# A change to a kernel

A Trainium2 kernel in Tile for eight cores. Each change is traced through the code before it is run; then its result is given, and at the end why.

## The inputs

From the reference program:

~~~python
D_MODEL = 1024
BATCH = 1
SEQ = 1024
DEPTH = 1
BRANCH_WIDTH = D_MODEL // 2
N_BRANCH = 3
FOX_HEAD_DIM = 64
FOX_HEADS = BRANCH_WIDTH // FOX_HEAD_DIM
FOX_BLOCK = 128
FOX_FORGET_BIAS = 2.0
ML_HEADS = 4
ML_DV = BRANCH_WIDTH // ML_HEADS
ML_DQK = ML_DV // 2
ML_CONV = 4
ML_CHUNK = 128
HG_HEADS = 4
HG_DV = BRANCH_WIDTH // HG_HEADS
HG_DK = 128
HG_CHUNK = 64
N_EXPERTS = 64
N_GROUPS = 8
TOPK_GROUPS = 4
TOP_K = 8
D_FF_EXPERT = D_MODEL // 4
D_FF_SHARED = D_MODEL // 4
ROUTE_SCALE = 2.5
MOE_BLOCK = 256
EPS = 1e-6
IN_SPLITS = (
    FOX_HEADS * FOX_HEAD_DIM, FOX_HEADS * FOX_HEAD_DIM, FOX_HEADS * FOX_HEAD_DIM, FOX_HEADS,
    2 * ML_HEADS * ML_DQK, ML_HEADS * ML_DV, ML_HEADS, ML_HEADS, ML_HEADS * ML_DV,
    HG_HEADS * HG_DK, HG_HEADS * HG_DK, HG_HEADS * HG_DV, HG_HEADS * HG_DV,
    N_BRANCH * D_MODEL,
)
kernel_name = "hybrid_fox_mlstm_hgrn2_moe_adaln"
~~~

The reference program's inputs, by name, type and shape, before any split over the cores:

~~~text
x: bfloat16 [1, 1024, 1024]
c: bfloat16 [1, 1024]
ada_w: bfloat16 [1, 1024, 6144]
ada_b: bfloat16 [1, 6144]
norm1_g: bfloat16 [1, 1024]
norm2_g: bfloat16 [1, 1024]
w_in: bfloat16 [1, 1024, 8208]
fox_bf: bfloat16 [1, 8]
fox_q_g: bfloat16 [1, 64]
fox_k_g: bfloat16 [1, 64]
mlstm_conv: bfloat16 [1, 4, 512]
mlstm_bi: bfloat16 [1, 4]
mlstm_bf: bfloat16 [1, 4]
mlstm_norm_g: bfloat16 [1, 512]
hgrn_lower_bounds: bfloat16 [1, 512]
hgrn_norm_g: bfloat16 [1, 512]
w_branch: bfloat16 [1, 3, 512, 1024]
w_out: bfloat16 [1, 1024, 1024]
router_w: bfloat16 [1, 1024, 64]
router_bias: bfloat16 [1, 64]
exp_w1: bfloat16 [1, 64, 1024, 256]
exp_w3: bfloat16 [1, 64, 1024, 256]
exp_w2: bfloat16 [1, 64, 256, 1024]
sh_w1: bfloat16 [1, 1024, 256]
sh_w3: bfloat16 [1, 1024, 256]
sh_w2: bfloat16 [1, 256, 1024]
~~~

## The kernel

This version passes the check below. Parts that the changes do not touch are left out, as marked.

~~~python
import contextlib
import numpy as np
import ml_dtypes
import concourse.bass as bass
import concourse.tile as tile
from concourse import mybir
from concourse.kernels.custom_comms.mesh import (
    tile_mesh_allgather_device,
    tile_mesh_alltoall_device,
    tile_mesh_reducescatter_device,
)
F32 = mybir.dt.float32
BF = mybir.dt.bfloat16
# ... lines 14 to 18 left out
OP = mybir.AluOpType
AX = mybir.AxisListType
RG = [list(range(8))]
EPS = 1e-6
NEG = -1e30
O_FQ, O_FK, O_FV, O_FF = 0, 512, 1024, 1536
O_MQ, O_MK, O_MV, O_MI, O_MF, O_MO = 1544, 1800, 2056, 2568, 2572, 2576
O_HF, O_HQ, O_HI, O_HG, O_G = 3088, 3600, 4112, 4624, 5136
# ... lines 27 to 30 left out
def _consts():
    s = np.arange(128)
    S, T = s[:, None], s[None, :]
# ... lines 34 to 46 left out
    neg = np.where(S > T, NEG, 0.0).astype(bf)
# ... lines 48 to 50 left out
    bd = np.zeros((128, 128), dtype=bf)
# ... lines 52 to 62 left out
def kernel(tc, ins, outs):
    nc = tc.nc
    out = outs[0]
    pid = nc.partition_id()
    C = {k: nc.inline_tensor(v, name="cst_" + k) for k, v in _consts().items()}
    V, A, T, G, S = nc.vector, nc.scalar, nc.tensor, nc.gpsimd, nc.sync
    def dma(o, i):
        S.dma_start(out=o, in_=i)
# ... lines 71 to 73 left out
    w_in = kp(ins["w_in"][0])
    es = contextlib.ExitStack()
    with es:
        cst = es.enter_context(tc.sbuf_pool(name="cst", bufs=1))
        per = es.enter_context(tc.sbuf_pool(name="per", bufs=1))
# ... lines 79 to 83 left out
        def psA(shape, dt=F32, name="pA"):
            return psp.tile(shape, dt, name=name, tag="A", bufs=4)
        def psS(shape, dt=F32, name="pS"):
            return psp.tile(shape, dt, name=name, tag="S", bufs=2)
# ... lines 88 to 92 left out
        head = hp.enter_context(tc.sbuf_pool(name="head", bufs=1))
        wk = hp.enter_context(tc.sbuf_pool(name="wk", bufs=2))
        xo = head.tile([128, 1024], BF, name="xo")
        dma(xo[:], x[bass.ds(pid * 128, 128), :])
        cond_b = cst.tile([128, 8], BF, name="cond_b")
        dma(cond_b[:], ins["c"][0].rearrange("(k p) -> p k", p=128))
        eyeb = ct("eyeb", [128, 128], BF)
        ada = kp(ins["ada_w"][0])
        adab_t = cst.tile([128, 6], BF, name="adab_t")
        adat = per.tile([128, 6, 8, 128], BF, name="adat", tag="AD")
        adaw = [adat[:, j] for j in range(6)]
        for j in range(2):
            dma(adaw[j], ada[:, :, bass.ds(pid * 128 + 1024 * j, 128)])
        dma(adab_t[:], ins["ada_b"][0].rearrange("(j c) -> c j", j=6)[bass.ds(pid * 128, 128), :])
        n1 = cst.tile([128, 8], BF, name="n1")
        dma(n1[:], ins["norm1_g"][0].rearrange("(k p) -> p k", p=128))
        eps = cst.tile([128, 1], F32, name="eps")
        V.memset(eps[:], EPS)
        one = cst.tile([128, 1], F32, name="one")
        V.memset(one[:], 1.0)
        onesb = cst.tile([128, 128], BF, name="onesb")
        V.memset(onesb[:], 1.0)
        onesf = cst.tile([128, 128], F32, name="onesf")
# ... lines 116 to 122 stand in the diff
        dma(wv[:, :, 449:450], w_in[:, :, bass.ds(pid // 2 + O_MI, 1)])
        dma(wv[:, :, 450:451], w_in[:, :, bass.ds(pid // 2 + O_MF, 1)])
        wq = wqg[:, 0:2048].rearrange("p (k c) -> p k c", k=8)
        dma(wq[:, :, 0:64], w_in[:, :, bass.ds(pid * 64 + O_FQ, 64)])
        dma(wq[:, :, 64:128], w_in[:, :, bass.ds(pid * 64 + O_FK, 64)])
        dma(wq[:, :, 128:192], w_in[:, :, bass.ds((pid // 2) * 64 + O_MQ, 64)])
        dma(wq[:, :, 192:256], w_in[:, :, bass.ds((pid // 2) * 64 + O_MK, 64)])
        wh = wqg[:, 2048:3072].rearrange("p (k c) -> p k c", k=8)
        dma(wh, w_in[:, :, bass.ds((pid // 2) * 128 + O_HQ, 128)])
        gb_b = cst.tile([128, 3], BF, name="gb_b")
        dma(gb_b[:, 0:1], ins["fox_bf"][0:1, bass.ds(pid, 1)].to_broadcast([128, 1]))
        dma(gb_b[:, 1:2], ins["mlstm_bi"][0:1, bass.ds(pid // 2, 1)].to_broadcast([128, 1]))
        dma(gb_b[:, 2:3], ins["mlstm_bf"][0:1, bass.ds(pid // 2, 1)].to_broadcast([128, 1]))
        fg_b = cst.tile([128, 1], BF, name="fg_b")
# ... lines 137 to 146 left out
        bd = ct("bd", [128, 128], BF)
        neg = ct("neg", [128, 128], BF)
# ... lines 149 to 155 left out
        for j in range(2, 6):
            dma(adaw[j], ada[:, :, bass.ds(pid * 128 + 1024 * j, 128)])
        n2 = cst.tile([128, 8], BF, name="n2")
# ... lines 159 to 161 left out
        rbias = per.tile([128, 64], BF, name="rbias")
        dma(rbias[:], ins["router_bias"][0:1, :].to_broadcast([128, 64]))
        iota = ct("iota", [128, 128], F16)
        tris = ct("tris", [128, 128], BF)
        moec = ct("moec", [128, 89], F32)
        wbr = per.tile([128, 12, 1024], BF, name="wbr", tag="big")
        for b in range(3):
            dma(wbr[:, b * 4:(b + 1) * 4, :], kp(ins["w_branch"][0, b]))
        zero = wk.tile([128, 1024], BF, name="zero", tag="t2", bufs=3)
        G.memset(zero[:], 0.0)
        dma(yd[:].rearrange("(a p) f -> p a f", p=128), zero[:].unsqueeze(1).to_broadcast([128, 9, 1024]))
        A.preload_act_table_set("natural_log_exp_and_others")
        actm = tc.manual_schedule(engines={mybir.EngineType.Activation})
        actm.__enter__()
        cs = cst.tile([128, 8], F32, name="cs")
        A.activation(cs[:], cond_b[:], AF.Exp, scale=-1.0)
        junk = wk.tile([128, 1024], BF, name="junk", bufs=1)
        ss = cst.tile([128, 1], F32, name="ss")
        A.activation(junk[:], xo[:], AF.Square, accum_out=ss[:])
        A.activation(ss[:], ss[:], AF.Ln, bias=eps[:], scale=1.0 / 1024)
        A.activation(ss[:], ss[:], AF.Exp, scale=-0.5)
        V.tensor_scalar(cs[:], cs[:], 1.0, None, OP.add)
        V.reciprocal(cs[:], cs[:])
        cond = cst.tile([128, 8], BF, name="cond")
# ... lines 186 to 192 stand in the diff
        V.tensor_copy(xs[:, 0:512].bitcast(BF), pt[:].rearrange("p a b -> p (a b)"))
        modown = cst.tile([128, 6], F32, name="modown")
        modB = cst.tile([128, 8, 4], F32, name="modB")
        def mods(js, dst):
            for i, j in enumerate(js):
                pm = psA([128, 1])
                for k in range(8):
                    T.matmul(pm[:], lhsT=adaw[j][:, k, :], rhs=cond[:, k:k + 1], start=(k == 0), stop=(k == 7))
                V.tensor_tensor(dst[:, i:i + 1], pm[:], adab_t[:, j:j + 1], OP.add)
        mods((0, 1), xs[:, 512:514])
        xg8 = head.tile([128, 8, 514], F32, name="xg8", tag="xE")
        tile_mesh_allgather_device(tc, xg8[:], xs[:], "R p f -> S p R f", replica_groups=RG)
        modA = xg8[:, :, 512:514]
        xnT = xg8[:, :, 0:512].bitcast(BF).rearrange("p r (k t) -> p r k t", k=8)
        a1 = cst.tile([128, 8], F32, name="a1")
        V.scalar_tensor_tensor(a1[:], modA[:, :, 1], 1.0, n1[:], OP.add, OP.mult)
        b1 = cst.tile([128, 8], F32, name="b1")
        V.tensor_copy(b1[:], modA[:, :, 0])
        hT = head.tile([128, 8, 1024], BF, name="hT", tag="hTX")
        for k in range(8):
            hk = hT[:, k, :].rearrange("p (r t) -> p r t", t=128)
            if k % 3 == 2:
                A.activation(hk, xnT[:, :, k, :], AF.Identity, bias=b1[:, k:k + 1], scale=a1[:, k:k + 1])
            else:
                V.tensor_scalar(hk, xnT[:, :, k, :], a1[:, k:k + 1], b1[:, k:k + 1], OP.mult, OP.add)
        def proj(w, c0, m, evac):
            for hf in range(2):
                p = psA([m, 512])
                for k in range(8):
                    T.matmul(p[:], lhsT=w[:, k, c0:c0 + m], rhs=hT[:, k, hf * 512:(hf + 1) * 512], start=(k == 0), stop=(k == 7))
                evac(slice(hf * 512, (hf + 1) * 512), p)
        vt = head.tile([128, 8, 3, 65], BF, name="vt")
        G.memset(vt[:, :, :, 64:65], 1.0)
        tk = head.tile([128, 8, 259], F32, name="tk", tag="tk")
        for t in range(8):
            p = psA([128, 451])
            for k in range(8):
                T.matmul(p[:], lhsT=hT[:, k, t * 128:(t + 1) * 128], rhs=wv[:, k, :], start=(k == 0), stop=(k == 7))
            V.tensor_copy(tk[:, t, :], p[:, 192:451])
# ... lines 232 to 237 stand in the diff
            A.activation(e, src, AF.Abs)
            A.activation(e, e, AF.Exp, scale=-1.0)
            A.activation(e, e, AF.Ln, bias=one[:])
            V.scalar_tensor_tensor(dst, src, 0.0, e, OP.min, OP.subtract)
        lfc = head.tile([128, 3, 8], F32, name="lfc")
# ... lines 243 to 245 left out
        eh = head.tile([128, 8, 128], F32, name="eh", tag="f4")
        logsig(lfh[:], tk[:, :, 128:256], eh[:])
        kt = head.tile([128, 8, 128], BF, name="kt")
        kd = head.tile([128, 8, 128], F32, name="kd", tag="f4")
        V.tensor_tensor(kd[:], lfh[:], tk[:, :, 128:256], OP.subtract)
        A.activation(kt[:], kd[:], AF.Exp)
        lpre = head.tile([128, 3, 8], F32, name="lpre")
        zer8 = cst.tile([128, 8], F32, name="zer8")
        V.memset(zer8[:], 0.0)
        V.memset(lpre[:], 0.0)
        for c_ in (0, 2):
            V.tensor_tensor_scan(lpre[:, c_, 1:8], lfc[:, c_, 0:7], zer8[:, 0:7], 0.0, OP.add, OP.add)
        pc = psA([128, 3, 8])
        T.matmul(pc[:].rearrange("p a b -> p (a b)"), lhsT=tri[:], rhs=lfc[:].rearrange("p a b -> p (a b)"), start=True, stop=False)
# ... lines 260 to 268 stand in the diff
        for j in range(3):
            V.tensor_copy(p3[:, :, j], r0[:])
            if j < 2:
                V.tensor_tensor(r0[:], r0[:], p3[:, :, j], OP.subtract)
        pr3 = psA([3, 8, 128], BF)
        for t in range(8):
            T.transpose(pr3[:, t, :], p3[:, t, :], eyeb[:])
        V.tensor_copy(kaug[64:67, :], pr3[:].rearrange("p a b -> p (a b)"))
        g = head.tile([128, 8], F32, name="g")
        V.tensor_tensor(g[:], zc[:, 1, :], cum[:, 2, :], OP.subtract)
        pg = psA([8, 128])
# ... lines 280 to 313 left out
        pgn = psA([24, 2, 128], BF)
        for j in range(2):
            T.transpose(pgn[:, j, :], gn3[:, j].rearrange("p a b -> p (a b)"), eyeb[:])
        gn = head.tile([24, 2, 128], BF, name="gn")
        V.tensor_copy(gn[:], pgn[:])
        ex = head.tile([128, 4, 8], F32, name="ex")
        V.tensor_tensor(ex[:, 0, :], nMc[:], cum[:, 2, :], OP.subtract)
# ... lines 321 to 327 stand in the diff
        E = head.tile([128, 9, 1024], BF, name="E", tag="xE")
        for t in range(8):
            pe = psS([128, 8, 128])
            for q4 in range(2):
                d = pe[:, q4 * 4:q4 * 4 + 4, :].rearrange("p a b -> p (a b)")
                bm = bmat[:, q4 * 4:q4 * 4 + 4, :].rearrange("p a b -> p (a b)")
                T.matmul(d, lhsT=lhi[:, t, :], rhs=bm, start=True, stop=True)
            A.activation(E[:, 0:8, t * 128:(t + 1) * 128], pe[:], AF.Exp)
        pe = psS([128, 8, 128])
        for t in range(8):
            T.matmul(pe[:, t, :], lhsT=lhi[:, t, :], rhs=bmat[:, 8, :], start=True, stop=True)
        A.activation(E[:, 8, :], pe[:].rearrange("p a b -> p (a b)"), AF.Exp)
        kh = head.tile([128, 1024], BF, name="kh")
        pk = psA([128, 8, 128], BF)
# ... lines 342 to 363 stand in the diff
        sg = wk.tile([128, 1024], BF, name="sg", tag="t2", bufs=3)
        osg = head.tile([128, 8, 2, 64], F32, name="osg")
        def ev_hq(sl, p):
            A.activation(sg[:, sl], p[:], AF.Sigmoid)
            V.tensor_tensor(qh[:, sl], p[:], sg[:, sl], OP.mult)
        proj(wh, 0, 128, ev_hq)
        proj(wq, 128, 128, lambda sl, p: V.tensor_copy(mpad[:, 8 + sl.start:8 + sl.stop], p[:]))
        cwd = head.tile([128, 4, 128], BF, name="cwd")
        cw = cst.tile([128, 4], F32, name="cw")
        G.tensor_copy(cw[:], cw_b[:])
        for j in range(4):
            G.tensor_scalar(cwd[:, j, :], eyeb[:], cw[:, j:j + 1], None, OP.mult)
        mqk = head.tile([128, 1024], BF, name="mqk")
        csg = wk.tile([128, 1024], BF, name="csg", tag="t2", bufs=3)
        for hf in range(2):
            sl = slice(hf * 512, (hf + 1) * 512)
            p = psA([128, 512])
            for j in range(4):
                T.matmul(p[:], lhsT=cwd[:, j, :], rhs=mpad[:, 5 + j + sl.start:5 + j + sl.stop], start=(j == 0), stop=(j == 3))
            A.activation(csg[:, sl], p[:], AF.Sigmoid)
            V.tensor_tensor(mqk[:, sl], p[:], csg[:, sl], OP.mult)
        mk = head.tile([64, 1024], BF, name="mk")
        dma(mk[:], mqk[64:128, :])
# ... lines 387 to 392 stand in the diff
                A.activation(gsnd[:, sl.start // 128:sl.stop // 128, i, :], p[:].rearrange("p (s t) -> p s t", t=128), AF.Sigmoid)
            proj(wgt, i * 128, 128, ev_g)
        gT = per.tile([128, 24, 128], BF, name="gT", tag="gT")
        tile_mesh_alltoall_device(tc, gT[:].rearrange("p (r i) t -> p r (i t)", i=3), gsnd[:].rearrange("p s i t -> p s (i t)"), replica_groups=RG)
        mods(range(2, 6), modown[:, 2:6])
        tile_mesh_allgather_device(tc, modB[:], modown[:, 2:6], "R p f -> S p R f", replica_groups=RG)
        a2 = cst.tile([128, 8], F32, name="a2")
        V.scalar_tensor_tensor(a2[:], modB[:, :, 2], 1.0, n2[:], OP.add, OP.mult)
        col3 = cst.tile([128, 3, 8], F32, name="col3")
        V.tensor_copy(col3[:, 0, :], a2[:])
        V.tensor_copy(col3[:, 1, :], modB[:, :, 1])
        V.tensor_copy(col3[:, 2, :], modB[:, :, 3])
        rT3 = cst.tile([8, 3, 128], F32, name="rT3")
# ... lines 406 to 410 left out
        rw = wk.tile([128, 8, 64], F32, name="rw", tag="t2", bufs=3)
        G.tensor_copy(rw[:], rw_b[:])
        pcr = psA([128, 64])
        for k in range(8):
            T.matmul(pcr[:], lhsT=modB[:, k, 1:2].to_broadcast([128, 128]), rhs=rw[:, k, :], start=(k == 0), stop=(k == 7))
        crow = per.tile([128, 64], F32, name="crow")
        V.tensor_copy(crow[:], pcr[:])
        rwa = per.tile([128, 8, 64], F32, name="rwa")
        G.tensor_tensor(rwa[:], rw[:], a2[:].unsqueeze(2).to_broadcast([128, 8, 64]), OP.mult)
        rows3 = per.tile([128, 3, 1024], F32, name="rows3", tag="AD")
        for j in range(3):
            dma(rows3[:, j, :], md[j:j + 1].rearrange("j r c -> j (r c)").to_broadcast([128, 1024]))
        a2row, sh2row, g2row = (rows3[:, j, :] for j in range(3))
# ... lines 424 to 445 stand in the diff
            pf.append(pfa[:, off:off + 1024 - 128 * j])
            off += 1024 - 128 * j
        for j in range(8):
            ps = psS([128, 1024])
            for c0 in range(j * 128, 1024, 128):
                i = c0 // 128
                d = ps[:, c0:c0 + 128]
                T.matmul(d, lhsT=kaug[:, j * 128:(j + 1) * 128], rhs=qaug[:, c0:c0 + 128], start=True, stop=False)
                T.matmul(d, lhsT=onesb[:], rhs=diag[:, i, :], start=False, stop=(i != j))
                if i == j:
                    T.matmul(d, lhsT=eyeb[:], rhs=negT[:], start=False, stop=True)
            A.activation(pf[j], ps[:, j * 128:], AF.Exp)
        for hf in range(2):
            po = psA([128, 4, 65])
            for i4 in range(4):
                i = hf * 4 + i4
                for j in range(i + 1):
# ... lines 463 to 475 stand in the diff
            T.matmul(pe[:, t, :], lhsT=gn[:, 0, :], rhs=oh24[:, t, :], start=True, stop=False)
            T.matmul(pe[:, t, :], lhsT=oh24[:, t, :], rhs=gn[:, 1, :], start=False, stop=False)
            T.matmul(pe[:, t, :], lhsT=eyeb[:], rhs=negT[:], start=False, stop=True)
        A.activation(wm, pe[:], AF.Exp)
        am = gs2[:, 1].rearrange("p (a b) -> p a b", a=8)
        ps = psS([128, 8, 128])
# ... lines 482 to 497 stand in the diff
            pin = psA([128, 4, 65])
            pit = psA([128, 4, 65])
            for i4 in range(4):
                t = hf * 4 + i4
                T.matmul(pin[:, i4, :], lhsT=am[:, t, :], rhs=vt[:, t, 1, :], start=True, stop=True)
                if t:
                    T.matmul(pit[:, i4, :], lhsT=mqk[0:64, t * 128:(t + 1) * 128], rhs=msb[t][:], start=True, stop=True)
            if hf == 0:
                V.tensor_copy(ym[:, 0, :], pin[:, 0, :])
                V.tensor_tensor(ym[:, 1:4, :], pit[:, 1:4, :], einter[:, 1:4].unsqueeze(2).to_broadcast([128, 3, 65]), OP.mult)
                V.tensor_tensor(ym[:, 1:4, :], ym[:, 1:4, :], pin[:, 1:4, :], OP.add)
            else:
                V.tensor_tensor(ym[:, hs_, :], pit[:], einter[:, hs_].unsqueeze(2).to_broadcast([128, 4, 65]), OP.mult)
                V.tensor_tensor(ym[:, hs_, :], ym[:, hs_, :], pin[:], OP.add)
        dn = head.tile([128, 8, 1], F32, name="dn")
        V.scalar_tensor_tensor(dn[:, :, 0], ym[:, :, 64], -1.0, ym[:, :, 64], OP.mult, OP.max)
        V.tensor_tensor(dn[:, :, 0], dn[:, :, 0], enm, OP.max)
        V.reciprocal(dn[:], dn[:])
        yv_ = ym[:, :, 0:64]
# ... lines 517 to 524 stand in the diff
        for i, h in enumerate(LEVELS):
# ... lines 526 to 531 stand in the diff
        G.memset(a32[:], 0.0)
        for li in range(6):
            ql, kl = (X[li + 2], X[li + 2]) if li < 5 else (qh[:], kh[:])
            ps = psA([128, 8, 32])
            for t in range(8):
                for b in range(4):
                    c0 = t * 128 + b * 32
                    T.matmul(ps[b * 32:(b + 1) * 32, t, :], lhsT=kl[:, c0:c0 + 32], rhs=ql[:, c0:c0 + 32], start=True, stop=True)
            V.copy_predicated(a32[:], masks[:, li:li + 1, :].to_broadcast([128, 8, 32]), ps[:])
        pb = psA([64, 8, 64])
        for t in range(8):
            T.matmul(pb[:, t, :], lhsT=X[0][:, t * 128:t * 128 + 64], rhs=X[0][:, t * 128 + 64:t * 128 + 128], start=True, stop=True)
        V.tensor_copy(at[0:64, :, 64:128], pb[:])
        pb = psA([128, 8, 32])
        for t in range(8):
            for b in (0, 64):
                c0 = t * 128 + b
                T.matmul(pb[b:b + 32, t, :], lhsT=X[1][:, c0:c0 + 32], rhs=X[1][:, c0 + 32:c0 + 64], start=True, stop=True)
        for b in (0, 64):
# ... lines 551 to 577 stand in the diff
            if t:
                T.matmul(po[:, t, :], lhsT=qa[:, t * 128:(t + 1) * 128], rhs=stbs[t][:], start=False, stop=True)
        yh = gs2[:, 2].bitcast(F32).rearrange("p (a b) -> p a b", a=8)
# ... lines 581 to 590 stand in the diff
            T.transpose(pt[:, k, :], xo[:, k * 128:(k + 1) * 128], eyeb[:])
        V.tensor_copy(xTo[:], pt[:])
        actm.__exit__(None, None, None)
        hp.close()
        moe = es.enter_context(tc.sbuf_pool(name="moe", bufs=1))
        mw = es.enter_context(tc.sbuf_pool(name="mw", bufs=2))
        w13 = moe.tile([128, 8, 8, 512], BF, name="w13")
        w2s = moe.tile([128, 8, 2, 1024], BF, name="w2s")
        def load_expert(g):
            for m, nm in enumerate(("exp_w1", "exp_w3")):
                dma(w13[:, g, :, m * 256:(m + 1) * 256], ins[nm][0].rearrange("e (k p) c -> p e k c", p=128)[:, bass.ds(pid + 8 * g, 1)].rearrange("p e k c -> p (e k) c"))
            dma(w2s[:, g], ins["exp_w2"][0].rearrange("e (k p) c -> p e k c", p=128)[:, bass.ds(pid + 8 * g, 1)].rearrange("p e k c -> p (e k) c"))
        big2 = per.tile([128, 12288], BF, name="big2", tag="big")
# ... lines 604 to 650 stand in the diff
            for i in range(4):
                r = hf * 4 + i
                for k in range(8):
                    T.matmul(p[:, i, :], lhsT=wout[:, k, r * 128:(r + 1) * 128], rhs=mgb[:, k, :], start=(k == 0), stop=(k == 7))
            for i in range(4):
                r = hf * 4 + i
                V.scalar_tensor_tensor(x1T[:, r, :], p[:, i, :], modB[:, r, 0:1], xTo[:, r, :], OP.mult, OP.add)
        xsq = ma[:, 2048:3072].rearrange("p (a b) -> p a b", a=8)
        A.activation(xsq, x1T, AF.Square)
        pl = psA([128, 64])
        for k in range(8):
            T.matmul(pl[:], lhsT=x1T[:, k, :], rhs=rwa[:, k, :], start=(k == 0), stop=(k == 7))
        pr = psA([128, 1])
# ... lines 664 to 700 left out
        wn = moe.tile([128, 8, 8], F16, name="wn")
        V.tensor_scalar(wn[:].rearrange("p c g -> p g c"), wsel[:].rearrange("p (g c) -> p g c", c=8), ws[:], 2.5, OP.mult, OP.mult)
        W = moe.tile([128, 8, 8], F16, name="W")
        tile_mesh_alltoall_device(tc, W[:], wn[:], replica_groups=RG)
        for hf in range(2):
            sl = slice(hf * 512, (hf + 1) * 512)
            V.scalar_tensor_tensor(h2f[:, sl], pxf[:, sl], rs2[:], a2row[:, sl], OP.mult, OP.mult)
            G.tensor_tensor(h2t[:, sl], h2f[:, sl], sh2row[:, sl], OP.add)
        A.copy(base[:], pxf)
        tile_mesh_allgather_device(tc, h2d[:], h2t[:], "R p f -> S (R p) f", replica_groups=RG)
        tok1, dco, e1, pad, bio = moec[:, 0:8], moec[:, 8:16], moec[:, 16:24], moec[:, 24:25], moec[:, 25:89]
        B8 = [128, 8, 8]
        M = moe.tile([128, 9, 8], BF, name="M")
# ... lines 714 to 724 stand in the diff
            T.matmul(pr[:, r + 1:9, :], lhsT=onesb[:], rhs=M[:, r:r + 1, :].to_broadcast([128, 8 - r, 8]), start=False, stop=(r == 7))
        ri = moe.tile([128, 8], I32, name="ri")
        V.tensor_scalar(ri[:], pr[:, 8, :], 127.0, None, OP.add)
        V.tensor_scalar(ri[:], ri[:], 7, None, OP.arith_shift_right)
        nx = moe.tile([128, 8], F32, name="nx")
        V.tensor_scalar(nx[:], ri[:], 1.0, 0.0, OP.subtract, OP.max)
        xe = moe.tile([128, 9], F32, name="xe")
        V.memset(xe[:], 0.0)
        zr = moe.tile([128, 8], F32, name="zr")
        V.memset(zr[:], 0.0)
        V.tensor_tensor_scan(xe[:, 1:9], nx[:], zr[:], 0.0, OP.add, OP.add)
        dd = moe.tile([128, 8], F32, name="dd")
        V.scalar_tensor_tensor(dd[:], xe[:, 0:8], 128.0, dco, OP.mult, OP.add)
# ... lines 738 to 792 left out
        def st_x(xg):
            pt = psA([128, 8, 128], BF)
# ... lines 795 to 808 left out
        def st_2(hid, wb):
            pt = psA([128, 2, 128], BF)
# ... lines 811 to 814 left out
            po = psS([128, 1024])
# ... lines 816 to 820 left out
        po = st_2(hs, lambda i, hf: sw2[:, i, hf * 512:(hf + 1) * 512])
        shr = ma[:, 0:2048].bitcast(F32)
        V.tensor_tensor(shr, po[:], g2row, OP.mult)
        G.tensor_tensor(base[:], base[:], shr, OP.add)
        ev = [b if b < 8 else nc.values_load(bei[0:1, b - 8:b - 7], engines=[mybir.EngineType.PE], min_val=0, max_val=7) for b in range(NB)]
        wo2 = per.tile([128, 8192], BF, name="wo2", tag="WO")
        xgs = [wo2[:, i * 1024:1024 + i * 1024] for i in range(4)]
        obs = [wo2[:, 4096 + i * 1024:5120 + i * 1024] for i in range(4)]
        xTs, hids = {}, {}
        for b in range(-2, NB + 1):
            if 0 <= b + 2 < NB:
# ... lines 832 to 837 stand in the diff
            if 0 <= b - 1 < NB:
                i = b - 1
                po = st_2(hids.pop(i), lambda ii, hf: w2f[:, bass.ds(ev[i] * 2048 + (ii * 1024 + hf * 512), 512)])
                V.tensor_tensor(obs[i % 4], po[:], g2row, OP.mult)
                G.indirect_dma_start(yd[:], bass.IndirectOffsetOnAxis(isc[:, i:i + 1], 0), obs[i % 4], None, compute_op=OP.add)
        slab = per.tile([128, 8, 1024], BF, name="slab", tag="big")
        tile_mesh_alltoall_device(tc, slab[:], yd[0:1024, :], "R (S p) f -> S p R f", replica_groups=RG)
        fin = moe.tile([128, 1024], BF, name="fin")
        for hf in range(2):
            sl = slice(hf * 512, (hf + 1) * 512)
            p = psA([128, 512])
# ... lines 849 to 854 left out
~~~

## The check

Each version is built for the chip and then run in the instruction-level simulator with its race detector on. The run must end, and the outputs must be finite and agree with the reference within bounds. A version can fail by a data race, a semaphore race, a deadlock, NaN or inf, wrong values, a read of memory that it has not written, or a refusal by the build. The simulator fills memory that was never written with NaN and refuses most reads of bytes that still belong to an earlier tile. Tile gives a tile its slot at its first write; tiles of one tag take their slots in the order in which the code first writes them, while other ready work may be reordered; a deadlock over slots is found when the kernel is built. The race detector takes semaphore waits and drains, with what follows from them, as order. Queue order serves between TensorE's matmuls and transposes, except in the row-tile case below; on another engine it does not order a compute instruction's write after an earlier compute instruction's read, whatever the distance. It also counts as data races, when nothing orders them, two engines on one PSUM bank and 32-partition quadrant, reads included; two matmuls from different row tiles of one tiling mode into one bank and quadrant; and two Pool instructions in which different Q7 cores both read or both write the same 16 partitions, the cores being counted from each operand's start partition. A wait on an engine's compute instruction covers its earlier compute instructions. Most reads of SBUF or PSUM bytes last written under another tensor's name are refused, padding included.

## Change 1, to the kernel above

~~~diff
--- before.py
+++ after.py
@@ -116,7 +116,10 @@
         V.memset(onesf[:], 1.0)
         wv = per.tile([128, 8, 451], BF, name="wv", tag="SW")
         wqg = per.tile([128, 8192], BF, name="wqg", tag="WO")
+        xs = head.tile([128, 514], F32, name="xs")
         for i, o in enumerate((O_FV, O_MV, O_HI, O_MO, O_HG)):
+            if i == 2:
+                G.tensor_copy(wv[0:1, 0, 128:129], xs[0:1, 512:513])
             dma(wv[:, :, i * 64:(i + 1) * 64], w_in[:, :, bass.ds(pid * 64 + o, 64)])
         dma(wv[:, :, 320:448], w_in[:, :, bass.ds((pid // 2) * 128 + O_HF, 128)])
         dma(wv[:, :, 448:449], w_in[:, :, bass.ds(pid + O_FF, 1)])
@@ -186,7 +189,6 @@
         V.tensor_tensor(cond[:], cs[:], cond_b[:], OP.mult)
         xn = wk.tile([128, 1024], BF, name="xn", tag="t2", bufs=3)
         V.tensor_scalar(xn[:], xo[:], ss[:], None, OP.mult)
-        xs = head.tile([128, 514], F32, name="xs")
         pt = psA([128, 8, 128], BF)
         for k in range(8):
             T.transpose(pt[:, k, :], xn[:, k * 128:(k + 1) * 128], eyeb[:])
@@ -232,6 +234,25 @@
             A.copy(vt[:, t, :, 0:64], p[:, 0:192].rearrange("p (a b) -> p a b", b=64))
         qf = head.tile([128, 1024], BF, name="qf")
         proj(wq, 0, 128, lambda sl, p: V.tensor_copy(qf[:, sl], p[:]))
+        kaug = head.tile([67, 1024], BF, name="kaug")
+        qaug = head.tile([67, 1024], BF, name="qaug")
+        G.memset(qaug[64:67, :], 1.0)
+        fg = cst.tile([128, 1], F32, name="fg")
+        V.tensor_scalar(fg[0:64, :], fg_b[0:64, :], 0.125, None, OP.mult)
+        V.tensor_copy(fg[64:128, :], fg_b[64:128, :])
+        fsq = wk.tile([128, 1024], BF, name="junk", bufs=1)
+        V.tensor_tensor(fsq[:], qf[:], qf[:], OP.mult)
+        frs = head.tile([128, 1024], F32, name="frs", tag="f4")
+        pfr = psS([128, 1024])
+        for hf in range(2):
+            sl = slice(hf * 512, (hf + 1) * 512)
+            T.matmul(pfr[:, sl], lhsT=bd[:], rhs=fsq[:, sl], start=True, stop=True)
+        A.activation(frs[:], pfr[:], AF.Ln, bias=eps[:], scale=1.0 / 64)
+        A.activation(frs[:], frs[:], AF.Exp, scale=-0.5)
+        ktmp = wk.tile([128, 1024], BF, name="ktmp", tag="t2", bufs=3)
+        V.scalar_tensor_tensor(ktmp[64:128, :], qf[64:128, :], fg[64:128, :], frs[64:128, :], OP.mult, OP.mult)
+        dma(kaug[0:64, :], ktmp[64:128, :])
+        V.scalar_tensor_tensor(qaug[0:64, :], qf[0:64, :], fg[0:64, :], frs[0:64, :], OP.mult, OP.mult)
         zc = head.tile([128, 3, 8], F32, name="zc")
         V.tensor_tensor(zc[:], tk[:, :, 256:259].rearrange("p t c -> p c t"), gb_b[:].unsqueeze(2).to_broadcast([128, 3, 8]), OP.add)
         def logsig(dst, src, e):
@@ -260,9 +281,6 @@
         T.matmul(pc[:].rearrange("p a b -> p (a b)"), lhsT=onesf[:], rhs=lpre[:].rearrange("p a b -> p (a b)"), start=False, stop=True)
         cum = head.tile([128, 3, 8], F32, name="cum")
         V.tensor_copy(cum[:], pc[:])
-        kaug = head.tile([67, 1024], BF, name="kaug")
-        qaug = head.tile([67, 1024], BF, name="qaug")
-        G.memset(qaug[64:67, :], 1.0)
         p3 = head.tile([128, 8, 3], BF, name="p3")
         r0 = head.tile([128, 8], F32, name="r0")
         V.tensor_scalar(r0[:], cum[:, 0, :], -1.0, None, OP.mult)
@@ -321,7 +339,6 @@
         V.tensor_tensor(ex[:, 1, :], nMc[:], mcb[:, 0:8], OP.add)
         V.tensor_tensor(ex[:, 2, :], g[:], mcb[:, 1:9], OP.subtract)
         V.tensor_tensor(ex[:, 3, :], mcb[:, 0:8], mcb[:, 1:9], OP.subtract)
-        A.activation(ex[:], ex[:], AF.Exp)
         enm, einter, win, mdec = (ex[:, i, :] for i in range(4))
         lhi = head.tile([128, 8, 128], F16, name="lhi")
         V.tensor_copy(lhi[:], lfh[:])
@@ -342,22 +359,26 @@
         for t in range(8):
             T.transpose(pk[:, t, :], kt[:, t, :], eyeb[:])
         V.tensor_copy(kh[:], pk[:].rearrange("p a b -> p (a b)"))
-        fg = cst.tile([128, 1], F32, name="fg")
-        V.tensor_scalar(fg[0:64, :], fg_b[0:64, :], 0.125, None, OP.mult)
-        V.tensor_copy(fg[64:128, :], fg_b[64:128, :])
-        fsq = wk.tile([128, 1024], BF, name="junk", bufs=1)
-        V.tensor_tensor(fsq[:], qf[:], qf[:], OP.mult)
-        frs = head.tile([128, 1024], F32, name="frs", tag="f4")
-        pfr = psS([128, 1024])
-        for hf in range(2):
-            sl = slice(hf * 512, (hf + 1) * 512)
-            T.matmul(pfr[:, sl], lhsT=bd[:], rhs=fsq[:, sl], start=True, stop=True)
-        A.activation(frs[:], pfr[:], AF.Ln, bias=eps[:], scale=1.0 / 64)
-        A.activation(frs[:], frs[:], AF.Exp, scale=-0.5)
-        ktmp = wk.tile([128, 1024], BF, name="ktmp", tag="t2", bufs=3)
-        V.scalar_tensor_tensor(ktmp[64:128, :], qf[64:128, :], fg[64:128, :], frs[64:128, :], OP.mult, OP.mult)
-        dma(kaug[0:64, :], ktmp[64:128, :])
-        V.scalar_tensor_tensor(qaug[0:64, :], qf[0:64, :], fg[0:64, :], frs[0:64, :], OP.mult, OP.mult)
+        ks = E[:, 8, :]
+        V.tensor_tensor(ks, kh[:], ks, OP.mult)
+        decl = head.tile([128, 8, 1], F32, name="decl")
+        V.tensor_copy(decl[:], E[:, 7, :].rearrange("p (n h) -> p n h", h=128)[:, :, 127:128])
+        kst = kt[:]
+        pt = psA([128, 8, 128], BF)
+        for t in range(8):
+            T.transpose(pt[:, t, :], ks[:, t * 128:(t + 1) * 128], eyeb[:])
+        V.tensor_copy(kst, pt[:])
+        st = head.tile([128, 64], F32, name="st")
+        V.memset(st[:], 0.0)
+        stbs = [None]
+        for t in range(7):
+            pu = psA([128, 64])
+            T.matmul(pu[:], lhsT=kst[:, t, :], rhs=vt[:, t, 2, 0:64], start=True, stop=True)
+            V.scalar_tensor_tensor(st[:], st[:], decl[:, t, :], pu[:], OP.mult, OP.add)
+            sb = head.tile([128, 64], BF, name="stb%d" % t)
+            G.tensor_copy(sb[:], st[:])
+            stbs.append(sb)
+        A.activation(ex[:], ex[:], AF.Exp)
         mpad = head.tile([128, 1032], BF, name="mpad")
         G.memset(mpad[:, 0:8], 0.0)
         qh = head.tile([128, 1024], BF, name="qh")
@@ -387,6 +408,35 @@
         A.activation(osg[:].rearrange("p a b c -> p a (b c)"), tk[:, :, 0:128], AF.Sigmoid)
         G.tensor_tensor(osg[:, :, 1, :], osg[:, :, 1, :], tk[:, :, 64:128], OP.mult)
         G.tensor_tensor(osg[:], osg[:], grow[:].unsqueeze(1).to_broadcast([128, 8, 2, 64]), OP.mult)
+        nmx = head.tile([128, 8], F32, name="nmx")
+        tk2 = head.tile([128, 1024], BF, name="tk2", tag="tk")
+        diag = tk2.rearrange("p (a b) -> p a b", a=8)
+        for i in range(8):
+            ps = psS([128, 1024])
+            n = (i + 1) * 128
+            for c0 in range(0, n, 512):
+                c1 = min(n, c0 + 512)
+                last = c1 == n
+                T.matmul(ps[:, c0:c1], lhsT=qaug[:, i * 128:(i + 1) * 128], rhs=kaug[:, c0:c1], start=True, stop=not last)
+                if last:
+                    T.matmul(ps[:, n - 128:n], lhsT=eyeb[:], rhs=neg[:], start=False, stop=True)
+            V.tensor_reduce(nmx[:, i:i + 1], ps[:, 0:n], axis=AX.X, op=OP.max, negate=True)
+            V.tensor_scalar(diag[:, i, :], eyeb[:], nmx[:, i:i + 1], None, OP.mult)
+        kw = head.tile([128, 8, 64], BF, name="kw")
+        pkm = psA([128, 8, 64], BF)
+        for t in range(8):
+            T.transpose(pkm[:, t, :], mqk[64:128, t * 128:(t + 1) * 128], eyeb[64:128, 64:128])
+        V.scalar_tensor_tensor(kw[:], pkm[:], 0.125, win.unsqueeze(2).to_broadcast([128, 8, 64]), OP.mult, OP.mult)
+        ms = head.tile([64, 65], F32, name="ms")
+        V.memset(ms[:], 0.0)
+        msb = [None]
+        for t in range(7):
+            pu = psA([64, 65])
+            T.matmul(pu[:], lhsT=kw[:, t, :], rhs=vt[:, t, 1, :], start=True, stop=True)
+            V.scalar_tensor_tensor(ms[:], ms[:], mdec[0:64, t:t + 1], pu[:], OP.mult, OP.add)
+            sb = head.tile([64, 65], BF, name="msb%d" % t)
+            G.tensor_copy(sb[:], ms[:])
+            msb.append(sb)
         gsnd = head.tile([128, 8, 3, 128], BF, name="gsnd", tag="gs")
         for i in range(3):
             def ev_g(sl, p, i=i):
@@ -424,22 +474,15 @@
         wout = per.tile([128, 8, 1024], BF, name="wout", tag="WO")
         dma(wout[:], kp(ins["w_out"][0]))
         A.preload_act_table_set("natural_log_exp_and_others")
-        yfull = head.tile([128, 8, 196], BF, name="yfull")
-        nmx = head.tile([128, 8], F32, name="nmx")
-        tk2 = head.tile([128, 4, 1024], BF, name="tk2", tag="tk")
+        yf = head.tile([128, 8, 64], BF, name="yf")
+        ym2 = head.tile([128, 8, 66], BF, name="ym2")
+        yh2 = head.tile([128, 8, 66], BF, name="yh2")
+        yfin = per.tile([128, 8, 64], BF, name="yfin")
+        ymin = per.tile([128, 8, 66], BF, name="ymin")
+        yhin = per.tile([128, 8, 66], BF, name="yhin")
+        def send_y(dst, src):
+            tile_mesh_alltoall_device(tc, dst[:].bitcast(F32), src[:].bitcast(F32), replica_groups=RG)
         gs2 = head.tile([128, 3, 1024], BF, name="gs2", tag="gs")
-        diag = tk2[:, 0].rearrange("p (a b) -> p a b", a=8)
-        for i in range(8):
-            ps = psS([128, 1024])
-            n = (i + 1) * 128
-            for c0 in range(0, n, 512):
-                c1 = min(n, c0 + 512)
-                last = c1 == n
-                T.matmul(ps[:, c0:c1], lhsT=qaug[:, i * 128:(i + 1) * 128], rhs=kaug[:, c0:c1], start=True, stop=not last)
-                if last:
-                    T.matmul(ps[:, n - 128:n], lhsT=eyeb[:], rhs=neg[:], start=False, stop=True)
-            V.tensor_reduce(nmx[:, i:i + 1], ps[:, 0:n], axis=AX.X, op=OP.max, negate=True)
-            V.tensor_scalar(diag[:, i, :], eyeb[:], nmx[:, i:i + 1], None, OP.mult)
         pfa = per.tile([128, 4608], BF, name="pfa", tag="SW")
         pf, off = [], 0
         for j in range(8):
@@ -463,13 +506,8 @@
                     T.matmul(po[:, i4, :], lhsT=pf[j][:, (i - j) * 128:(i - j + 1) * 128], rhs=vt[:, j, 0, :], start=(j == 0), stop=(j == i))
             rc = wk.tile([128, 4, 1], F32, name="rc")
             V.reciprocal(rc[:], po[:, :, 64:65])
-            V.tensor_tensor(yfull[:, hf * 4:hf * 4 + 4, 0:64], po[:, :, 0:64], rc[:].to_broadcast([128, 4, 64]), OP.mult)
-        ssend = yfull[:, :, 192:196].bitcast(F32)
-        kw = head.tile([128, 8, 64], BF, name="kw")
-        pkm = psA([128, 8, 64], BF)
-        for t in range(8):
-            T.transpose(pkm[:, t, :], mqk[64:128, t * 128:(t + 1) * 128], eyeb[64:128, 64:128])
-        V.scalar_tensor_tensor(kw[:], pkm[:], 0.125, win.unsqueeze(2).to_broadcast([128, 8, 64]), OP.mult, OP.mult)
+            V.tensor_tensor(yf[:, hf * 4:hf * 4 + 4, :], po[:, :, 0:64], rc[:].to_broadcast([128, 4, 64]), OP.mult)
+        send_y(yfin, yf)
         wm = gs2[:, 0].rearrange("p (a b) -> p a b", a=8)
         pe = psS([128, 8, 128])
         for t in range(8):
@@ -482,16 +520,6 @@
         for t in range(8):
             T.matmul(ps[:, t, :], lhsT=mk[:, t * 128:(t + 1) * 128], rhs=mqk[0:64, t * 128:(t + 1) * 128], start=True, stop=True)
         V.scalar_tensor_tensor(am, ps[:], 0.125, wm, OP.mult, OP.mult)
-        ms = head.tile([64, 65], F32, name="ms")
-        V.memset(ms[:], 0.0)
-        msb = [None]
-        for t in range(7):
-            pu = psA([64, 65])
-            T.matmul(pu[:], lhsT=kw[:, t, :], rhs=vt[:, t, 1, :], start=True, stop=True)
-            V.scalar_tensor_tensor(ms[:], ms[:], mdec[0:64, t:t + 1], pu[:], OP.mult, OP.add)
-            sb = head.tile([64, 65], BF, name="msb%d" % t)
-            G.tensor_copy(sb[:], ms[:])
-            msb.append(sb)
         ym = head.tile([128, 8, 65], F32, name="ym")
         for hf in range(2):
             hs_ = slice(hf * 4, hf * 4 + 4)
@@ -517,8 +545,9 @@
         V.tensor_tensor(yv_, yv_, dn[:].to_broadcast([128, 8, 64]), OP.mult)
         sqm = wk.tile([128, 8, 64], F32, name="sqm", bufs=1)
         V.tensor_tensor(sqm[:], yv_, yv_, OP.mult)
-        V.tensor_reduce(ssend[:, :, 0:1], sqm[:], axis=AX.X, op=OP.add)
-        V.tensor_tensor(yfull[:, :, 64:128], yv_, osg[:, :, 0, :], OP.mult)
+        V.tensor_reduce(ym2[:, :, 64:66].bitcast(F32), sqm[:], axis=AX.X, op=OP.add)
+        V.tensor_tensor(ym2[:, :, 0:64], yv_, osg[:, :, 0, :], OP.mult)
+        send_y(ymin, ym2)
         XA = head.tile([128, 7, 1024], BF, name="XA", tag="hTX")
         X = [XA[:, i, :] for i in range(7)]
         khv, qhv = kh[:], qh[:]
@@ -526,6 +555,8 @@
             xv, ev, kv, qv = (a.rearrange("p (n two h) -> p n two h", two=2, h=h) for a in (X[i], E[:, i, :], khv, qhv))
             V.tensor_tensor(xv[:, :, 0, :], kv[:, :, 0, :], ev[:, :, 0, :], OP.mult)
             V.tensor_tensor(xv[:, :, 1, :], qv[:, :, 1, :], ev[:, :, 1, :], OP.mult)
+        qa = E[:, 7, :]
+        V.tensor_tensor(qa, qh[:], qa, OP.mult)
         at = head.tile([128, 8, 128], BF, name="at")
         G.memset(at[:], 0.0)
         a32 = head.tile([128, 8, 32], BF, name="a32")
@@ -551,27 +582,6 @@
             V.tensor_copy(at[b:b + 32, :, b + 32:b + 64], pb[b:b + 32, :, :])
         for b in range(4):
             G.tensor_copy(at[b * 32:(b + 1) * 32, :, b * 32:(b + 1) * 32], a32[b * 32:(b + 1) * 32, :, :])
-        qa = tk2[:, 1]
-        V.tensor_tensor(qa, qh[:], E[:, 7, :], OP.mult)
-        ks = tk2[:, 2]
-        V.tensor_tensor(ks, kh[:], E[:, 8, :], OP.mult)
-        decl = head.tile([128, 8, 1], F32, name="decl")
-        V.tensor_copy(decl[:], E[:, 7, :].rearrange("p (n h) -> p n h", h=128)[:, :, 127:128])
-        kst = tk2[:, 3].rearrange("p (a b) -> p a b", a=8)
-        pt = psA([128, 8, 128], BF)
-        for t in range(8):
-            T.transpose(pt[:, t, :], ks[:, t * 128:(t + 1) * 128], eyeb[:])
-        V.tensor_copy(kst, pt[:])
-        st = head.tile([128, 64], F32, name="st")
-        V.memset(st[:], 0.0)
-        stbs = [None]
-        for t in range(7):
-            pu = psA([128, 64])
-            T.matmul(pu[:], lhsT=kst[:, t, :], rhs=vt[:, t, 2, 0:64], start=True, stop=True)
-            V.scalar_tensor_tensor(st[:], st[:], decl[:, t, :], pu[:], OP.mult, OP.add)
-            sb = head.tile([128, 64], BF, name="stb%d" % t)
-            G.tensor_copy(sb[:], st[:])
-            stbs.append(sb)
         po = psA([128, 8, 64])
         for t in range(8):
             T.matmul(po[:, t, :], lhsT=at[:, t, :], rhs=vt[:, t, 2, 0:64], start=True, stop=(t == 0))
@@ -581,10 +591,46 @@
         V.tensor_copy(yh, po[:])
         sqh = wk.tile([128, 8, 64], F32, name="sqm", bufs=1)
         V.tensor_tensor(sqh[:], yh, yh, OP.mult)
-        V.tensor_reduce(ssend[:, :, 1:2], sqh[:], axis=AX.X, op=OP.add)
-        V.tensor_tensor(yfull[:, :, 128:192], yh, osg[:, :, 1, :], OP.mult)
-        yin = per.tile([128, 8, 196], BF, name="yin")
-        tile_mesh_alltoall_device(tc, yin[:].bitcast(F32), yfull[:].bitcast(F32), replica_groups=RG)
+        V.tensor_reduce(yh2[:, :, 64:66].bitcast(F32), sqh[:], axis=AX.X, op=OP.add)
+        V.tensor_tensor(yh2[:, :, 0:64], yh, osg[:, :, 1, :], OP.mult)
+        send_y(yhin, yh2)
+        ma = per.tile([128, 6144], BF, name="ma", tag="SW")
+        yr = ma[:, 0:1536].rearrange("p (a b c) -> p a b c", a=3, b=4)
+        yT = ma[:, 1536:3072].rearrange("p (a b) -> p a b", a=12)
+        mg = ma[:, 3072:5120].bitcast(F32).rearrange("p (a b) -> p a b", a=8)
+        mgb = ma[:, 5120:6144].rearrange("p (a b) -> p a b", a=8)
+        ssq = cst.tile([128, 3, 4, 1], F32, name="ssq")
+        def branch(b, src, pool):
+            yrb = yr[:, b].rearrange("p h (two d) -> p h two d", two=2)
+            yv = src[:, :, 0:64].rearrange("p (h two) d -> p h two d", two=2)
+            if b == 0:
+                G.tensor_copy(yrb, yv)
+            else:
+                sv_ = src[:, :, 64:66].bitcast(F32).rearrange("p (h two) b -> p h two b", two=2)
+                V.tensor_tensor(ssq[:, b], sv_[:, :, 0, :], sv_[:, :, 1, :], OP.add)
+                A.activation(ssq[:, b], ssq[:, b], AF.Ln, bias=eps[:], scale=1.0 / 128)
+                A.activation(ssq[:, b], ssq[:, b], AF.Exp, scale=-0.5)
+                V.tensor_tensor(yrb, yv, ssq[:, b].unsqueeze(3).to_broadcast([128, 4, 2, 64]), OP.mult)
+            pt = psA([128, 4, 128], BF)
+            for i in range(4):
+                T.transpose(pt[:, i, :], yr[:, b, i, :], eyeb[:])
+            V.tensor_copy(yT[:, b * 4:b * 4 + 4, :], pt[:])
+            for hf in range(2):
+                sl = slice(hf * 4, hf * 4 + 4)
+                p = psA([128, 4, 128])
+                for i in range(4):
+                    r = hf * 4 + i
+                    for k in range(4):
+                        T.matmul(p[:, i, :], lhsT=wbr[:, b * 4 + k, r * 128:(r + 1) * 128], rhs=yT[:, b * 4 + k, :], start=(k == 0), stop=(k == 3))
+                gsl = gT[:, b * 8 + hf * 4:b * 8 + hf * 4 + 4, :]
+                if b == 0:
+                    V.tensor_tensor(mg[:, sl, :], p[:], gsl, OP.mult)
+                else:
+                    tmp = pool.tile([128, 4, 128], F32, name="tmp", tag="sqm", bufs=1)
+                    V.tensor_tensor(tmp[:], p[:], gsl, OP.mult)
+                    V.tensor_tensor(mg[:, sl, :] if b == 1 else mgb[:, sl, :], mg[:, sl, :], tmp[:], OP.add)
+        branch(0, yfin, wk)
+        branch(1, ymin, wk)
         xTo = per.tile([128, 8, 128], BF, name="xTo", tag="xTo")
         pt = psA([128, 8, 128], BF)
         for k in range(8):
@@ -604,47 +650,12 @@
         B = big2[:, 0:4096].bitcast(F16).rearrange("p (j c) -> p j c", c=128)
         sw13 = big2[:, 4096:8192].rearrange("p (k c) -> p k c", k=8)
         sw2 = big2[:, 8192:10240].rearrange("p (k c) -> p k c", k=2)
-        ma = per.tile([128, 6144], BF, name="ma", tag="SW")
         for g in range(4):
             load_expert(g)
         dma(sw13[:, :, 0:256], kp(ins["sh_w1"][0]))
         dma(sw13[:, :, 256:512], kp(ins["sh_w3"][0]))
         dma(sw2, kp(ins["sh_w2"][0]))
-        A.preload_act_table_set("natural_log_exp_and_others")
-        yr = ma[:, 0:1536].rearrange("p (a b c) -> p a b c", a=3, b=4)
-        G.tensor_copy(yr[:, 0].rearrange("p h (two d) -> p h two d", two=2), yin[:, :, 0:64].rearrange("p (h two) d -> p h two d", two=2))
-        ssv = yin[:, :, 192:196].bitcast(F32).rearrange("p (h two) b -> p b h two", two=2)
-        ssq = moe.tile([128, 2, 4, 1], F32, name="ssq")
-        V.tensor_tensor(ssq[:, :, :, 0], ssv[:, :, :, 0], ssv[:, :, :, 1], OP.add)
-        A.activation(ssq[:], ssq[:], AF.Ln, bias=eps[:], scale=1.0 / 128)
-        A.activation(ssq[:], ssq[:], AF.Exp, scale=-0.5)
-        for b in range(2):
-            V.tensor_tensor(yr[:, b + 1].rearrange("p h (two d) -> p h two d", two=2),
-                            yin[:, :, 64 + b * 64:128 + b * 64].rearrange("p (h two) d -> p h two d", two=2),
-                            ssq[:, b].unsqueeze(3).to_broadcast([128, 4, 2, 64]), OP.mult)
-        yT = ma[:, 1536:3072].rearrange("p (a b) -> p a b", a=12)
-        for b in range(3):
-            pt = psA([128, 4, 128], BF)
-            for i in range(4):
-                T.transpose(pt[:, i, :], yr[:, b, i, :], eyeb[:])
-            V.tensor_copy(yT[:, b * 4:b * 4 + 4, :], pt[:])
-        mg = ma[:, 3072:5120].bitcast(F32).rearrange("p (a b) -> p a b", a=8)
-        mgb = ma[:, 5120:6144].rearrange("p (a b) -> p a b", a=8)
-        tmp = moe.tile([128, 4, 128], F32, name="tmp")
-        for hf in range(2):
-            sl = slice(hf * 4, hf * 4 + 4)
-            for b in range(3):
-                p = psA([128, 4, 128])
-                for i in range(4):
-                    r = hf * 4 + i
-                    for k in range(4):
-                        T.matmul(p[:, i, :], lhsT=wbr[:, b * 4 + k, r * 128:(r + 1) * 128], rhs=yT[:, b * 4 + k, :], start=(k == 0), stop=(k == 3))
-                gsl = gT[:, b * 8 + hf * 4:b * 8 + hf * 4 + 4, :]
-                if b == 0:
-                    V.tensor_tensor(mg[:, sl, :], p[:], gsl, OP.mult)
-                else:
-                    V.tensor_tensor(tmp[:], p[:], gsl, OP.mult)
-                    V.tensor_tensor(mg[:, sl, :] if b == 1 else mgb[:, sl, :], mg[:, sl, :], tmp[:], OP.add)
+        branch(2, yhin, moe)
         x1T = ma[:, 0:2048].bitcast(F32).rearrange("p (a b) -> p a b", a=8)
         for hf in range(2):
             p = psA([128, 4, 128])
@@ -714,11 +725,13 @@
         V.memset(M[:, 8, :], 0.0)
         Ms = M[:, 0:8, :]
         V.tensor_scalar(Ms, W[:], 0.0, None, OP.is_gt)
-        for g in range(4, 8):
-            G.tensor_copy(w13[0:1, g, 0, 0:1], W[0:1, 0, 0:1])
-            G.tensor_copy(w13[0:1, g, 0, 256:257], W[0:1, 0, 0:1])
-            G.tensor_copy(w2s[0:1, g, 0, 0:1], W[0:1, 0, 0:1])
+        def load_after(g, src):
+            G.tensor_copy(w13[0:1, g, 0, 0:1], src)
+            G.tensor_copy(w13[0:1, g, 0, 256:257], src)
+            G.tensor_copy(w2s[0:1, g, 0, 0:1], src)
             load_expert(g)
+        load_after(4, W[0:1, 0, 0:1])
+        load_after(5, W[0:1, 0, 0:1])
         pr = psA([128, 9, 8])
         T.matmul(pr[:].rearrange("p a b -> p (a b)"), lhsT=tris[:], rhs=M[:].rearrange("p a b -> p (a b)"), start=True, stop=False)
         for r in range(8):
@@ -832,6 +845,8 @@
                 i = b + 2
                 G.indirect_dma_start(xgs[i % 4], None, h2d[:], bass.IndirectOffsetOnAxis(ig[:, i:i + 1], 0))
             if 0 <= b + 1 < NB:
+                if b in (-1, 0):
+                    load_after(b + 7, xgs[b + 1][0:1, 0:1])
                 xTs[b + 1] = st_x(xgs[(b + 1) % 4])
             if 0 <= b < NB:
                 hids[b] = st_1(xTs.pop(b), sv[:, 1, b:b + 1], lambda k: w13f[:, bass.ds(ev[b] * 4096 + k * 512, 512)])
~~~

### Trace

1. Hunks in order.
 - 116: `xs` (head, [128,514] F32) is declared earlier; at `i == 2` a Pool copy goes from `xs[0:1, 512:513]` to `wv[0:1, 0, 128:129]`.
 - 186: the old `xs` declaration is removed.
 - 232/260/342: `kaug`, `qaug`, `fg`, `fsq`, `frs` (tag f4), `pfr` (tag S) and `ktmp` (tag t2) move ahead of `zc`.
 - 321/342: the Exp on `ex` moves down; the HGRN state chain moves up, with `ks` in `E[:, 8]` and `kst` in `kt`.
 - 387/424/463/482: `nmx`, `diag` in a smaller `tk2` (tag tk), `kw`, `ms` and `msb` move before the gates; `yfull` splits into `yf`, `ym2`, `yh2` with three all-to-alls.
 - 517/526/551: the sums of squares go into columns 64:66; `qa` is in place in `E[:, 7]`.
 - 581/604: `ma` (tag SW) and `branch` are added; branches 0 and 1 run before `hp.close()`, branch 2 after.
 - 714/832: `load_after` orders experts 4, 5, then 6 and 7 behind Pool copies.

2. First hunk, by hand. Trips i=0 and i=1 write `wv` columns 0:64 and 64:128 by DMA. At i=2, `G.tensor_copy(wv[0:1, 0, 128:129], xs[0:1, 512:513])` comes before the DMA into columns 128:192. Trips 3 and 4 write 192:256 and 256:320. The destination element is partition 0, k=0, column 128, inside the i=2 DMA's range, so the later DMA overwrites it and the tracked write-after-write orders the two. Operands: bf16 and F32 in SBUF, one partition each, legal for Pool. The destination side closes.

3. Who writes `xs[0:1, 512:513]` before that copy? The declaration stands immediately above the loop, and the whole stretch between declaration and copy is printed: it holds only the `for` line, the `if`, and two DMAs into `wv`. The first writer of any byte of `xs` is `V.tensor_copy(xs[:, 0:512].bitcast(BF), ...)`, far down. Column 512 is first written by `mods((0, 1), xs[:, 512:514])`, through `V.tensor_tensor(dst[:, i:i + 1], pm[:], adab_t[:, j:j + 1], OP.add)`, later still.

4. Could the scheduler turn the copy into a wait for `mods`? Dependencies come from the access history in code order. When the copy is traced, `xs` has no writer, so there is no read-after-write edge. The later `mods` write instead gets a write-after-read edge to the copy, the reverse of what a delaying copy would need. The tile gets its slot at first write, and the copy precedes every write. The read therefore touches four bytes that nothing wrote under the name `xs`: NaN-filled or another owner's. That the result is overwritten in `wv` does not make the source read legal under the check.

5. Does the same shape at `load_after` fail? `W` is written by an all-to-all before `load_after(4, W[0:1, 0, 0:1])`. For b=-1, `load_after(6, xgs[0][0:1, 0:1])` follows the gather for i=0 issued at b=-2; for b=0, `load_after(7, xgs[1]...)` follows the gather at b=-1. Both sources are written first. Expert slots 6 and 7 are loaded before the calls of `st_1` at b=6 and b=7. These close by real producers.

6. Query/key hunk: `qf`, `bd`, `fg_b` and `eps` are produced above. Tag f4 now goes frs, eh, kd; `frs` is last read by the `qaug` product, which precedes `eh`. Tag t2 keeps the order zero, xn, ktmp, sg. `kaug[64:67]` is still written later from `pr3`, and the `nmx` loop reads `kaug` after it. Closed.

7. State chain: `kt` is read by the eight `pk` transposes before `V.tensor_copy(kst, pt[:])`, a tracked write after read. `ks` overwrites `E[:, 8]` after its Exp. `decl` takes column 127 of every block of `E[:, 7]` before `qa` overwrites it. The level loop reads `E[:, i, :]` and writes `X[i]`, of which there are seven, so slice 7 is not touched. Closed.

8. `ex` Exp: `win` and `mdec` are first read in `kw` and `ms`, after the moved Exp in code order. `einter` and `enm` are read later too. Closed.

9. `tk2` needs `tk` released. `tk` is 8*259*4 = 8288 bytes; its last printed reads are in the `osg` lines, directly above. `tk2` takes 2048 bytes, written by the `diag` products and read by the `onesb` matmuls. No printed cycle.

10. Sends: `ym2` and `yh2` rows are 66 bf16 = 132 bytes, 33 F32 words. Columns 0:64 and 64:66 are both fully written. `yf` is 64 wide and written for hf=0 (0:4) and hf=1 (4:8). No padding goes out unwritten.

11. Branches: `ma` shares SW with `wv` and `pfa`; `pfa`'s last read is the `po` matmuls, before branch 0 writes `yr`. `ssq[:, b]` is [128,4,1] and matches `sv_[:, :, 0, :]`. `tmp` is 4*128*4 = 2048 bytes, equal to `sqm` in that tag. Branch 2 reads `wbr` after `big2` (same tag) is written in code order; the release of `wbr` depends on all its accessors, so those DMAs wait for it, and branch 2 itself needs nothing from `big2`. Closed.

12. Weighing: the later moves keep a producer before each read. The early Pool copy has none on any schedule, and it is among the kernel's first Pool instructions, so it is met before everything else. The forecast is a refusal for reading unwritten `xs` bytes; the residual doubt is whether the builder itself complains first about a tile read before its first write.

Verdict before the run: it reads memory that it has not written, or goes out of bounds (chance of passing: 3 in 100).

### Result

The version read memory that it had not written, or went out of bounds.

~~~text
concourse.bass_interp.WorkerFailure: Worker process crashed during simulation: 1 (exit code 1), 2 (exit code 1), 3 (exit code 1), 4 (exit code 1), 5 (exit code 1), 6 (exit code 1), 7 (exit code 1), 8 (exit code 1)
Worker 1 raised RuntimeError: Attempt to read data for sbuf tensor xs_144 (id: 18) accessed memory that's uninitialized
(The other workers' errors are in this exception's `raised`, and on stderr.)
~~~

## Trying a fix

Step 3 of the trace found this fault: the message names `xs_144`, the tile of the Pool copy from `xs[0:1, 512:513]`, on workers 1 to 8. The gate needs a source already written; `adaw[1]`, which `mods` reads, is loaded above and still holds back the third `wv` load.

~~~diff
--- before.py
+++ after.py
@@ -120,5 +120,5 @@
         for i, o in enumerate((O_FV, O_MV, O_HI, O_MO, O_HG)):
             if i == 2:
-                G.tensor_copy(wv[0:1, 0, 128:129], xs[0:1, 512:513])
+                G.tensor_copy(wv[0:1, 0, 128:129], adaw[1][0:1, 0, 0:1])
             dma(wv[:, :, i * 64:(i + 1) * 64], w_in[:, :, bass.ds(pid * 64 + o, 64)])
         dma(wv[:, :, 320:448], w_in[:, :, bass.ds((pid // 2) * 128 + O_HF, 128)])
~~~

The DMA into `adaw[1]` precedes the copy in code, so the copy waits for written bytes, and the third `wv` load waits for the copy and overwrites its element. The awaited DMA is issued earlier and depends on nothing later, so no cycle arises. Both operands are one bf16 element on partition 0, and no space is added. The main risk is a fault in the moved chains or the three sends that the early stop hid; their printed producers and tags look sound. Chance of passing: 82 in 100.

The patched version passed the check.

The run confirms that a written source ends the refusal, with the other hunks left in; it tested none of them alone, and was not on a chip. "on workers 1 to 8" is too wide: `xs_144` is printed for worker 1, and only exit codes for the others. The patch cures the fault, but the third `wv` load now waits for the load of `adaw[1]`, not for a value in `xs`; in change 1 it did not wait for such a value either, since no writer of `xs` was traced before the copy. Placing the copy and load after `mods((0, 1), xs[:, 512:514])` would give that.

## Why change 1 failed

The check refuses most reads of memory that the version has not written, and Tile takes a read's data dependency from the writers traced before it, so here the copy did not wait for the later writes of `xs`. Before the change these lines were safe because the five `wv` loads read nothing from `xs`.

On a chip the copied value would be replaced: the i = 2 DMA writes columns 128:192 after the copy, ordered by the overlap at column 128. Stale bytes would reach no result, so by the code only the checker objects, though the intended delay of the loads would be lost. Not run on a chip.

The trace in hindsight. The forecast was right. Steps 3 and 4 are the deciding steps, and both hold.

Step 5 is true but incomplete where it says "Expert slots 6 and 7 are loaded before the calls of `st_1` at b=6 and b=7." For b of 8 and above `ev[b]` is a run-time value from 0 to 7, so slots 6 and 7 can be read there too. Those trips come later still in code order, so the loads at b = -1 and 0 precede them as well.

The result settles the doubt in step 12: the build accepted the early read and the simulator refused it. The failure did not test the run-time parts of steps 5 to 11. The patched version passed with all of their hunks in place, which agrees with them together but proves none of them alone.

To carry over. When a small copy is added in Tile to delay loads behind some value, check that the value's producer is traced earlier in the code than the copy: moving only the `tile()` declaration up gives a name, not a writer.
